# A change to a kernel

A Trainium2 kernel in Tile. Each change is traced through the code before it is run; then its result is given, and at the end why.

## The inputs

From the reference program:

~~~python
D_MODEL = 1024
BATCH = 1
SEQ = 128
DEPTH = 2
DEC_BATCH = 1
DEC_SEQ = 1024
PAST_LEN = 256
GRID_W = 64
N_MIXERS = 2
N_GLA_LAYERS = (DEPTH + N_MIXERS - 1) // N_MIXERS
N_FNET_LAYERS = DEPTH // N_MIXERS
GLA_HEADS = 4
GLA_QK = D_MODEL // 2
GLA_V = D_MODEL
GLA_DK = GLA_QK // GLA_HEADS
GLA_DV = GLA_V // GLA_HEADS
GATE_RANK = 16
GATE_TAU = 16.0
CHUNK = 64
GLA_IN = 2 * GLA_QK + 2 * GLA_V + 2 * GATE_RANK
FNET_GROUPS = 4
FNET_GW = D_MODEL // FNET_GROUPS
FFN_DIM = 2816
CONV_W = 3
EPS = 1e-6
kernel_name = "hybrid_gla_fnet_diffusion_step"
_drawn_inputs = setup_inputs
def setup_inputs(seed: int = 0) -> dict:
    key = jax.random.key(seed)
    ks = jax.random.split(key, 24)
    f32 = jnp.float32
    nrm = lambda k, shape, s: jax.random.normal(k, shape, f32) * s
    D = D_MODEL
    return {
        'x_prompt': nrm(ks[0], (BATCH, SEQ, D), 1.0),
        'x_sample': nrm(ks[1], (DEC_BATCH, DEC_SEQ, D), 1.0),
        'state_gla': nrm(ks[2], (DEC_BATCH, N_GLA_LAYERS, 2, GLA_HEADS, GLA_DK, GLA_DV), 0.5),
        'c': nrm(ks[3], (DEC_BATCH, D), 1.0),
        'c_ctx': nrm(ks[4], (D,), 1.0),
        'norm_mix_g': 1.0 + nrm(ks[5], (DEPTH, D), 0.02),
        'norm_ffn_g': 1.0 + nrm(ks[6], (DEPTH, D), 0.02),
        'w_mod': nrm(ks[7], (DEPTH, D, 6 * D), 0.5 * D ** -0.5),
        'b_mod': nrm(ks[8], (DEPTH, 6 * D), 0.02),
        'gla_w_in': nrm(ks[9], (N_GLA_LAYERS, D, GLA_IN), D ** -0.5),
        'gla_w_g2': nrm(ks[10], (N_GLA_LAYERS, 2, GATE_RANK, GLA_QK), GATE_RANK ** -0.5),
        'gla_b_g': nrm(ks[11], (N_GLA_LAYERS, 2, GLA_QK), 0.1),
        'gla_norm_g': 1.0 + nrm(ks[12], (N_GLA_LAYERS, GLA_DV), 0.02),
        'gla_w_o': nrm(ks[13], (N_GLA_LAYERS, GLA_V, D), GLA_V ** -0.5),
        'fnet_w_in': nrm(ks[14], (N_FNET_LAYERS, D, D), D ** -0.5),
        'fnet_w_o': nrm(ks[15], (N_FNET_LAYERS, D, D), D ** -0.5),
        'ffn_w_up': nrm(ks[16], (DEPTH, D, 2 * FFN_DIM), D ** -0.5),
        'ffn_conv_w': nrm(ks[17], (DEPTH, CONV_W, FFN_DIM), CONV_W ** -0.5),
        'ffn_conv_b': nrm(ks[18], (DEPTH, FFN_DIM), 0.02),
        'ffn_w_down': nrm(ks[19], (DEPTH, FFN_DIM, D), FFN_DIM ** -0.5),
        'final_norm_g': 1.0 + nrm(ks[20], (D,), 0.02),
    }
def setup_inputs(seed=0):
    import zlib
    import numpy as np
    out = dict(_drawn_inputs(seed))
    spreads = {}
    factors = {'state_gla': 8.0,
     'norm_ffn_g': 7.225,
     'gla_norm_g': 8.0,
     'ffn_conv_b': 8.0,
     'final_norm_g': 2.946}
    for name, (base, spread) in spreads.items():
        noise = np.random.default_rng([zlib.crc32(name.encode()), seed]).standard_normal(out[name].shape)
        drawn = base * np.exp(spread * noise) if base else spread * noise
        out[name] = __import__('jax').numpy.asarray(drawn.astype(out[name].dtype))
    for name, factor in factors.items():
        out[name] = (out[name] * factor).astype(out[name].dtype)
    return out
~~~

## The kernel

This version passes the check below. Parts that the changes do not touch are left out, as marked.

~~~python
import numpy as np
import concourse.bass as bass
import concourse.tile as tile
from concourse import mybir
F32 = mybir.dt.float32
F32R = mybir.dt.float32r
I32 = mybir.dt.int32
U8 = mybir.dt.uint8
AF = mybir.ActivationFunctionType
ALU = mybir.AluOpType
PSUM = bass.MemoryType.PSUM
DRAM = bass.MemoryType.DRAM
P = 128
D = 1024
KT = D // P
LAT = 1024
CTX = 128
T = LAT + CTX
CH = 384
NCH = 3
FFN = 2816
NF = FFN // P
H = 4
EPS = 1e-6
TAU = 16.0
LEVELS = (64, 32, 16, 8, 4, 2, 1)
NP2 = 258 + 256
EXP_SET = "natural_log_exp_and_others"
DBG = None
def trunk(tc, a, o):
    nc = tc.nc
    V, S, G, PE = nc.vector, nc.scalar, nc.gpsimd, nc.tensor
    from contextlib import ExitStack
    ctx = ExitStack()
    con = ctx.enter_context(tc.tile_pool(name="con", bufs=1))
    sb = ctx.enter_context(tc.tile_pool(name="sb", bufs=1))
    pp = ctx.enter_context(tc.tile_pool(name="pp", bufs=1, space=PSUM))
    dr = ctx.enter_context(tc.tile_pool(name="dr", bufs=1, space=DRAM))
    def page(name, dt=F32):
        return sb.tile([P, 2 * T], dt, tag="u", bufs=14, name=name)
    def t15(name, dt=F32):
        return sb.tile([P, CH], dt, tag="t", bufs=5, name=name)
    def t30(name, dt=F32):
        return sb.tile([P, 2, CH], dt, tag="m3", bufs=5, name=name)
    def mm_ps(name):
        return pp.tile([P, 512], F32, tag="mm", bufs=4, name=name)
    def at_ps(name):
        return pp.tile([P, 512], F32, tag="at", bufs=4, name=name)
    def cols(ch):
        return slice(ch * CH, (ch + 1) * CH)
    def parts(ch):
        return [(slice(0, CH), 0)] if ch < 2 else [(slice(0, LAT - 2 * CH), 0), (slice(LAT - 2 * CH, CH), 1)]
    def raw_w(src, n, name):
        raw = sb.tile([P, 1032], F32, tag="wr", bufs=2, name=name)
        nc.sync.dma_start(raw[:, :n], src)
        return raw
    def split(raw, n, name):
        hi = sb.tile([P, 1032], F32R, tag="wh", bufs=6, name=name + "h")
        lo = sb.tile([P, 1032], F32R, tag="wh", bufs=6, name=name + "l")
        S.activation(hi[:, :n], raw[:, :n], AF.Copy)
        G.tensor_tensor(lo[:, :n], raw[:, :n], hi[:, :n].bitcast(F32), op=ALU.subtract)
        return hi, lo
    def weight(src, n, name):
        with tc.high_priority():
            return split(raw_w(src, n, name), n, name)
    def mm3(ps, whl, xhl, first, last):
        (wh, wl), (xh, xl) = whl, xhl
        PE.matmul(ps, lhsT=wh, rhs=xh, start=first, stop=False)
        PE.matmul(ps, lhsT=wh, rhs=xl, start=False, stop=False)
        PE.matmul(ps, lhsT=wl, rhs=xh, start=False, stop=last)
    def const(name, shape, dt=F32, src=None):
        t = con.tile(shape, dt, name=name)
        if src is not None:
            nc.sync.dma_start(t, src)
        return t
    cs = const("cs", [P, KT, 32], src=a["cc"])
    sel = const("sel", [P, 8], src=a["sel"])
# ... lines 78 to 80 left out
    ident = const("ident", [P, P], src=a["ident"])
    bmod = const("bmod", [P, 2, 6, 8], src=a["bmod"])
    gains = const("gains", [P, 5, KT], src=a["gains"])
    b_g = const("b_g", [P, 2, H], src=a["b_g"])
# ... lines 85 to 88 left out
    mraw = sb.tile([P, 1032], F32, tag="wr", bufs=2, name="mraw")
    nc.sync.dma_start(mraw[:, :len(LEVELS) * P], a["mask"])
    V.tensor_copy(mask.rearrange("p l i -> p (l i)"), mraw[:, :len(LEVELS) * P])
    nones = const("nones", [P, P])
# ... lines 93 to 95 left out
    mean = const("mean", [P, 2])
    V.memset(mean, 1.0 / D)
    epsc = const("epsc", [P, 1])
    V.memset(epsc, EPS)
    reset = const("reset", [P, CH])
    V.memset(reset, 1.0)
    V.memset(reset.rearrange("p (c i) -> p c i", i=P)[:, :, 0:1], 0.0)
    modT = const("modT", [P, 2, 6, 8, 2])
    scA = const("scA", [P, 4, 8, 2])
    def mod_pair(l, jp, get):
        ps = at_ps(f"mod{l}{jp}")
        for k in range(KT):
            w = get(k)
            for g in range(4):
                PE.matmul(ps[32 * g:32 * g + 32, :], lhsT=cs[:, k, :], rhs=w[g],
                          start=(k == 0), stop=(k == KT - 1), tile_position=(0, 32 * g))
        row = sb.tile([P, 2, CH], F32, tag="m3", bufs=5, name=f"mrow{l}{jp}")
        row = row.rearrange("p a b -> p (a b)")[:, :512]
        S.activation(row, ps, AF.Copy)
        pt = at_ps(f"modt{l}{jp}")
        for s4 in range(4):
            PE.matmul(pt[:, s4 * 8:s4 * 8 + 8], lhsT=row[:, s4 * P:(s4 + 1) * P], rhs=sel, start=True, stop=True)
        pv = pt[:, :32].rearrange("p (s g c) -> p g s c", s=4, g=4)
        for jj in range(2):
            j = 2 * jp + jj
            bv = bmod[:, l, j, :].rearrange("p (g s) -> p g s", g=2)[:, :, :, None].to_broadcast([P, 2, 4, 2])
            V.tensor_tensor(modT[:, l, j].rearrange("p (g s) c -> p g s c", g=2),
                            pv[:, 2 * jj:2 * jj + 2], bv, op=ALU.add)
    def mod_ring(l, jp):
        def get(k):
            ws = [raw_w(a["wmod"][l, 2 * jp + jj, k], 1024, f"wm{l}{jp}{k}{jj}") for jj in range(2)]
            return [ws[g // 2][:, (g % 2) * 512:(g % 2) * 512 + 512] for g in range(4)]
        mod_pair(l, jp, get)
    def scale_of(i, l, j):
        V.scalar_tensor_tensor(scA[:, i], modT[:, l, j], 1.0, gains[:, i, :, None].to_broadcast([P, 8, 2]),
                               op0=ALU.add, op1=ALU.mult)
        return lambda m, c: scA[:, i, m, c:c + 1]
    def vec(l, j):
        return lambda m, c: modT[:, l, j, m, c:c + 1]
    def rstd(X, ch):
        acc = t15(f"acc{ch}")
        for m in range(KT):
            if m == 0:
                S.activation(acc, X(m, ch), AF.Square)
            else:
                sq = t15(f"sq{ch}")
                S.activation(sq, X(m, ch), AF.Square)
                V.tensor_tensor(acc, acc, sq, op=ALU.add)
        ps = at_ps(f"var{ch}")
        for c in range(3):
            PE.matmul(ps[:, 2 * c:2 * c + 2], lhsT=acc[:, c * P:(c + 1) * P], rhs=mean, start=True, stop=True)
        v = sb.tile([P, 3, 4], F32, tag="nw", bufs=2, name=f"nw{ch}")
        half, y, w = (v[:, :, i] for i in range(3))
        V.tensor_scalar(w, ps[:, :6].rearrange("p (c two) -> p c two", two=2)[:, :, 0], EPS, None, op0=ALU.add)
        V.tensor_scalar(half, w, 0.5, None, op0=ALU.mult)
        V.tensor_scalar(y.bitcast(I32), w.bitcast(I32), 1, None, op0=ALU.logical_shift_right)
        V.tensor_scalar(y.bitcast(I32), y.bitcast(I32), -1, 0x5F3759DF, op0=ALU.mult, op1=ALU.add)
        for _ in range(3):
            V.tensor_tensor(w, y, y, op=ALU.mult)
# ... lines 155 to 162 left out
    def norm_split(X, ch, A, B, Hp):
        pr = rstd(X, ch)
        for m in range(KT):
            hi, lo = Hp[m][:, ch * CH:(ch + 1) * CH], Hp[m][:, T + ch * CH:T + (ch + 1) * CH]
            u = t15(f"u{ch}")
            for s, c in parts(ch):
                V.scalar_tensor_tensor(u[:, s], X(m, ch)[:, s], A(m, c), pr[:, s], op0=ALU.mult, op1=ALU.mult)
                S.activation(hi[:, s], u[:, s], AF.Identity, bias=B(m, c))
                V.scalar_tensor_tensor(lo[:, s], u[:, s], B(m, c), hi[:, s].bitcast(F32),
                                       op0=ALU.add, op1=ALU.subtract)
    def xpages(name):
        pages = [page(f"{name}{i}") for i in range(4)]
        def X(m, ch):
            return pages[m // 2][:, (m % 2) * T + ch * CH:(m % 2) * T + (ch + 1) * CH]
        def whole(m):
            return pages[m // 2][:, (m % 2) * T:(m % 2) * T + T]
        return pages, X, whole
    def load_x(pages, src):
        for i in range(4):
            nc.sync.dma_start(pages[i].rearrange("p (m t) -> p m t", m=2),
                              src[2 * i:2 * i + 2].rearrange("m p t -> p m t"))
    def hcol(Hp, k, ch):
        return Hp[k][:, ch * CH:(ch + 1) * CH], Hp[k][:, T + ch * CH:T + (ch + 1) * CH]
    xp, X, _ = xpages("x")
    load_x(xp, a["xT"])
    def get0(k):
        w = page(f"wm0_{k}")
        nc.sync.dma_start(w[:, :2048].rearrange("p (j n) -> p j n", j=2), a["wmod"][0, 0:2, k].rearrange("j p n -> p j n"))
        return [w[:, g * 512:(g + 1) * 512] for g in range(4)]
    mod_pair(0, 0, get0)
    Hp = [page(f"h{k}", F32R) for k in range(KT)]
    A, B = scale_of(0, 0, 1), vec(0, 0)
    for ch in range(NCH):
        norm_split(X, ch, A, B, Hp)
    W3 = sb.tile([P, 2, 512], F32R, tag="w4", bufs=1, name="W3")[:96]
    w3r = sb.tile([P, 1032], F32, tag="wr", bufs=2, name="w3r")
    nc.sync.dma_start(w3r[:96, :1024], a["wg2"])
    w3f = W3.rearrange("p z n -> p (z n)")
    S.activation(w3f, w3r[:96, :1024], AF.Copy)
    V.tensor_tensor(w3f[64:96], w3r[64:96, :1024], w3f[64:96].bitcast(F32), op=ALU.subtract)
    def proj(whl, evict, n=P, name="pj"):
        for ch in range(NCH):
            ps = mm_ps(f"{name}{ch}")
            for k in range(KT):
                mm3(ps[:n, :CH], [w[:, k * n:(k + 1) * n] for w in whl], hcol(Hp, k, ch), k == 0, k == KT - 1)
            evict(ch, ps)
    G3 = sb.tile([P, T], F32R, tag="g4", bufs=1, name="G3")[:96]
    def ev_glr(ch, ps):
        S.activation(G3[:, cols(ch)], ps[:96, :CH], AF.Copy)
        V.tensor_tensor(G3[32:64, cols(ch)], ps[32:64, :CH], G3[32:64, cols(ch)].bitcast(F32), op=ALU.subtract)
    proj(weight(a["wglr"], KT * 96, "wglr"), ev_glr, n=96, name="glr")
    ot_dram = [dr.tile([2, P, T], F32, name=f"ot{h}") for h in range(3)]
    FB = T
    def gla_qk(h):
        qk = page(f"qk{h}")
        proj(weight(a["wqkvr"][h, 1], 1024, f"wk{h}"),
             lambda ch, ps: V.tensor_copy(qk[:, cols(ch)], ps[:, :CH]), name="pk")
        proj(weight(a["wqkvr"][h, 0], 1024, f"wq{h}"),
             lambda ch, ps: S.activation(qk[:, T + ch * CH:T + (ch + 1) * CH], ps[:, :CH], AF.Copy,
                                         scale=float(P) ** -0.5), name="pq")
        return qk
    def gla_gates(h):
        bb = page(f"bb{h}")
        for ch in range(NCH):
            for z in range(2):
                ps = mm_ps(f"lg{z}")
                PE.matmul(ps[:, :CH], lhsT=W3[:, z, h * P:(h + 1) * P], rhs=G3[:, cols(ch)], start=True, stop=True)
                e, m = t15("ge"), t15("gm")
                bias = b_g[:, z, h:h + 1]
                S.activation(e, ps[:, :CH], AF.Abs, bias=bias)
                V.tensor_scalar(m, ps[:, :CH], bias, 0.0, op0=ALU.add, op1=ALU.min)
                S.activation(e, e, AF.Exp, scale=-1.0)
                S.activation(e, e, AF.Ln, bias=1.0)
                V.tensor_tensor(m, m, e, op=ALU.subtract)
                out = bb[:, z * FB + ch * CH:z * FB + (ch + 1) * CH]
                if z == 0:
                    V.tensor_tensor_scan(out, reset, m, 0.0, op0=ALU.mult, op1=ALU.add)
                else:
                    V.tensor_tensor_scan(out[:, ::-1], reset, m[:, ::-1], 0.0, op0=ALU.mult, op1=ALU.add)
        return bb
    def gla_v(h):
        v = page(f"v{h}")
        whl = [weight(a["wqkvr"][h, 2 + i], 1024, f"wv{h}{i}") for i in range(2)]
        for c in range(9):
            ps = mm_ps(f"pv{c}")
            for k in range(KT):
                wh, wl = (w[:, (k % 4) * 256:(k % 4) * 256 + 256] for w in whl[k // 4])
                xh, xl = Hp[k][:, c * P:(c + 1) * P], Hp[k][:, T + c * P:T + (c + 1) * P]
                mm3(ps[:, :256], (xh, xl), (wh, wl), k == 0, k == KT - 1)
            S.activation(v[:, c * 256:(c + 1) * 256], ps[:, :256], AF.Copy)
        return v
    def gla_r(h):
        r = page(f"r{h}")
        for i in range(2):
            proj(weight(a["wqkvr"][h, 4 + i], 1024, f"wr{h}{i}"),
                 lambda ch, ps: S.activation(r[:, i * T + ch * CH:i * T + (ch + 1) * CH], ps[:, :CH], AF.Copy),
                 name="pr")
        with tc.tile_critical():
            S.activation(r, r, AF.Silu)
            S.preload_act_table_set(EXP_SET)
        return r
    def view(t, off, *dims):
        return bass.AP(tensor=t.tensor, offset=t.offset + off, ap=[list(t.ap[0]), *[list(d) for d in dims]])
    def new_state(z, h, ps):
        st = sb.tile([P, 256], F32, tag="sb", bufs=5, name="ns")
        V.tensor_copy(st, ps[:, :256])
        nc.sync.dma_start(o["state"][z, h], st)
    def khat(qk, bb, z, cg):
        e = t15("ke")
        ref = view(bb, z * FB + cg * CH + (P - 1 if z == 0 else 0), [P, 3], [0, P])
        b = bb[:, z * FB + cg * CH:z * FB + (cg + 1) * CH]
        V.tensor_tensor(e.rearrange("p (c i) -> p c i", i=P), ref, b.rearrange("p (c i) -> p c i", i=P), op=ALU.subtract)
        S.activation(e, e, AF.Exp, scale=1.0 / TAU)
        G.tensor_tensor(e, e, qk[:, cols(cg)], op=ALU.mult)
        ps = at_ps("kt")
        for c in range(3):
            PE.transpose(ps[:, c * P:(c + 1) * P], e[:, c * P:(c + 1) * P], ident)
        kt = sb.tile([P, CH], F32, tag="kt", bufs=2, name="kt")
        S.activation(kt, ps[:, :CH], AF.Copy)
        return kt
    def kv(kt, v, c):
        ps = at_ps("kv")
        PE.matmul(ps[:, :256], lhsT=kt[:, (c % 3) * P:(c % 3 + 1) * P], rhs=v[:, c * 256:(c + 1) * 256],
                  start=True, stop=True)
        return ps
    def attention(h, qk, bb, v, r):
        dec = sb.tile([P, 2, 9], F32, tag="dec", bufs=2, name="dec")
        S.activation(dec, view(bb, P - 1, [FB - P + 1, 2], [P, 9]), AF.Exp, scale=1.0 / TAU)
        sf = page(f"sf{h}")
        nc.sync.dma_start(sf[:, :256], a["state"][0, h])
        for cg in range(3):
            kt = khat(qk, bb, 0, cg)
            for c in range(3 * cg, 3 * cg + 3):
                if c == 7:
                    continue
                ps = kv(kt, v, c)
                if c == 8:
                    new_state(0, h, ps)
                else:
                    V.scalar_tensor_tensor(sf[:, (c + 1) * 256:(c + 2) * 256], sf[:, c * 256:(c + 1) * 256],
                                           dec[:, 0, c:c + 1], ps[:, :256], op0=ALU.mult, op1=ALU.add)
        s_b = sb.tile([P, 256], F32, tag="sb", bufs=5, name="sb")
        nc.sync.dma_start(s_b, a["state"][1, h])
        sbs = {7: s_b}
        for cg in (2, 1, 0):
            kt = khat(qk, bb, 1, cg)
            for c in range(3 * cg + 2, 3 * cg - 1, -1):
                if c == 0:
                    continue
                ps = kv(kt, v, c)
                if c == 8:
                    new_state(1, h, ps)
                else:
                    s_n = sb.tile([P, 256], F32, tag="sb", bufs=5, name="sb")
                    V.scalar_tensor_tensor(s_n, sbs[c], dec[:, 1, c:c + 1], ps[:, :256], op0=ALU.mult, op1=ALU.add)
                    sbs[c - 1] = s_n
            att = t15("A")
            ps = at_ps("lv")
            for c in range(3):
                s = cg * CH + c * P
                PE.matmul(ps[:, c * P:(c + 1) * P], lhsT=qk[:, s:s + P], rhs=qk[:, T + s:T + s + P], start=True, stop=True)
            S.activation(att, ps[:, :CH], AF.Copy, scale=2.0)
            for li, s in enumerate(LEVELS):
                nb = CH // (2 * s)
                base = cg * CH
                e, kq = t30("le"), t30("lkq")
                ref = view(bb, base + s - 1, [2 * s, nb], [FB + 1, 2], [0, s])
                if s > 1:
                    V.tensor_tensor(view(e, 0, [2 * s, nb], [s, 2], [1, s]), ref,
                                    view(bb, base, [2 * s, nb], [FB + s, 2], [1, s]), op=ALU.subtract)
                V.tensor_tensor(view(e, CH + s, [2 * s, nb], [-s, 2], [1, s]),
                                view(bb, base + s, [2 * s, nb], [FB - s, 2], [1, s]), ref, op=ALU.subtract)
                if s > 1:
                    S.activation(e, e, AF.Exp, scale=1.0 / TAU)
                    V.tensor_tensor(kq, e, view(qk, base, [T, 2], [1, CH]), op=ALU.mult)
                    kk, kb = kq, 0
                else:
                    S.activation(e[:, 1], e[:, 1], AF.Exp, scale=1.0 / TAU)
                    V.tensor_tensor(kq[:, 1], e[:, 1], qk[:, T + base:T + base + CH], op=ALU.mult)
                    kk, kb = qk, base
                ps = at_ps("lv")
                for c in range(3):
                    PE.matmul(ps[:, c * P:(c + 1) * P], lhsT=view(kk, kb + c * P, [1, P]),
                              rhs=kq[:, 1, c * P:(c + 1) * P], start=True, stop=True)
                V.copy_predicated(att.rearrange("p (c i) -> p c i", i=P),
                                  mask[:, li, None, :].to_broadcast([P, 3, P]),
                                  ps[:, :CH].rearrange("p (c i) -> p c i", i=P))
            qb = t30("qb")
            S.activation(qb, view(bb, cg * CH, [FB, 2], [1, CH]), AF.Exp, scale=1.0 / TAU)
            V.tensor_tensor(qb, qb, view(qk, T + cg * CH, [0, 2], [1, CH]), op=ALU.mult)
            po = [at_ps(f"o{d}") for d in range(2)]
            for d in range(2):
                for c in range(3):
                    cc = 3 * cg + c
                    out = po[d][:, c * P:(c + 1) * P]
                    PE.matmul(out, lhsT=v[:, cc * 256 + d * P:cc * 256 + (d + 1) * P], rhs=att[:, c * P:(c + 1) * P],
                              start=True, stop=(cc == 8))
                    if cc < 8:
                        PE.matmul(out, lhsT=sf[:, cc * 256 + d * P:cc * 256 + (d + 1) * P],
                                  rhs=qb[:, 0, c * P:(c + 1) * P], start=False, stop=False)
                        PE.matmul(out, lhsT=sbs[cc][:, d * P:(d + 1) * P],
                                  rhs=qb[:, 1, c * P:(c + 1) * P], start=False, stop=True)
            sq0, sq1 = t15("os0"), t15("os1")
            S.activation(sq0, po[0][:, :CH], AF.Square)
            S.activation(sq1, po[1][:, :CH], AF.Square)
            V.tensor_tensor(sq0, sq0, sq1, op=ALU.add)
            ps = at_ps("ov")
            PE.matmul(ps[:, :CH], lhsT=o256, rhs=sq0, start=True, stop=True)
            S.activation(sq1, ps[:, :CH], AF.Ln, bias=epsc[:, 0:1])
# ... lines 372 to 384 left out
    def split_ot(h, d, cg, src):
        if (h, d) not in ots:
            ots[h, d] = page(f"ot{h}{d}", F32R)
        hi = ots[h, d][:, cols(cg)]
        lo = ots[h, d][:, T + cg * CH:T + (cg + 1) * CH]
        S.activation(hi, src, AF.Copy)
        V.tensor_tensor(lo, src, hi.bitcast(F32), op=ALU.subtract)
    def load_ot(h):
        for cg in range(3):
            raw = t30("otr")
            nc.sync.dma_start(raw, ot_dram[h][:, :, cols(cg)].rearrange("d p t -> p d t"))
            for d in range(2):
                split_ot(h, d, cg, raw[:, d])
    def w_out(hs, X):
        gate = vec(0, 2)
        for m2 in range(4):
            whl = weight(a["gwo"][hs[0] // 2, m2], 1024, f"wo{hs[0]}{m2}")
            for mi in range(2):
                m = 2 * m2 + mi
                for ch in range(NCH):
                    ps = mm_ps(f"wo{ch}")
                    for k in range(4):
                        q = mi * 512 + k * P
                        t = ots[hs[k // 2], k % 2]
                        mm3(ps[:, :CH], [w[:, q:q + P] for w in whl],
                            (t[:, cols(ch)], t[:, T + ch * CH:T + (ch + 1) * CH]), k == 0, k == 3)
                    for s, c in parts(ch):
                        x = X(m, ch)[:, s]
                        V.scalar_tensor_tensor(x, ps[:, s], gate(m, c), x, op0=ALU.mult, op1=ALU.add)
    qk, bb = gla_qk(0), gla_gates(0)
    v = gla_v(0)
    for h in range(H):
        r = gla_r(h)
        attention(h, qk, bb, v, r)
        if h == 0:
            mod_ring(0, 1)
            mod_ring(0, 2)
        if h < 3:
            qk, bb = gla_qk(h + 1), gla_gates(h + 1)
            v = gla_v(h + 1)
    xp, X, Xw = xpages("x1")
    load_x(xp, a["xT"])
    load_ot(0)
    load_ot(1)
    w_out((0, 1), X)
    load_ot(2)
    w_out((2, 3), X)
    if DBG:
        DBG("gla", tc, X)
    def ffn(l, X):
        Hp = [page(f"fh{l}{k}", F32R) for k in range(KT)]
        A, B = scale_of(2 * l + 1, l, 4), vec(l, 3)
        for ch in range(NCH):
            norm_split(X, ch, A, B, Hp)
        gate = vec(l, 5)
        for fb in range(0, NF, 2):
            hid, wds = [], []
            for f in (fb, fb + 1):
                hd = page(f"hid{l}{f % 2}", F32R)
                hid.append(hd)
                wa = weight(a["wup"][l, f, 0], 1024, f"wa{l}_{f}")
                wg = weight(a["wup"][l, f, 1], 1024, f"wg{l}_{f}")
                w0, w1, w2 = (convw[:, l, i, f:f + 1] for i in range(3))
                for ch in range(NCH):
                    pa, pg = mm_ps("pa"), mm_ps("pg")
                    for w, ps in ((wa, pa), (wg, pg)):
                        for k in range(KT):
                            mm3(ps[:, :CH], [x[:, k * P:(k + 1) * P] for x in w], hcol(Hp, k, ch), k == 0, k == KT - 1)
                    t = t15("cv")
                    S.activation(t, pa[:, :CH], AF.Identity, bias=convb[:, l, f:f + 1], scale=w1)
                    av = pa[:, :CH].rearrange("p (r i) -> p r i", i=64)
                    tv = t.rearrange("p (r i) -> p r i", i=64)
                    V.scalar_tensor_tensor(tv[:, :, 1:], av[:, :, :-1], w0, tv[:, :, 1:], op0=ALU.mult, op1=ALU.add)
                    V.scalar_tensor_tensor(tv[:, :, :-1], av[:, :, 1:], w2, tv[:, :, :-1], op0=ALU.mult, op1=ALU.add)
                    if ch == 2:
                        b = LAT - 2 * CH + 64
                        V.scalar_tensor_tensor(t[:, b:b + 1], pa[:, b - 1:b], w0, t[:, b:b + 1], op0=ALU.mult, op1=ALU.add)
                        V.scalar_tensor_tensor(t[:, b - 1:b], pa[:, b:b + 1], w2, t[:, b - 1:b], op0=ALU.mult, op1=ALU.add)
                    S.activation(t, t, AF.Silu)
                    V.tensor_tensor(t, t, pg[:, :CH], op=ALU.mult)
                    hi, lo = hd[:, cols(ch)], hd[:, T + ch * CH:T + (ch + 1) * CH]
                    S.activation(hi, t, AF.Copy)
                    V.tensor_tensor(lo, t, hi.bitcast(F32), op=ALU.subtract)
            wds = [weight(a["wdn"][l, f], 1024, f"wd{l}_{f}") for f in (fb, fb + 1)]
            for ch in range(NCH):
                for m in range(KT):
                    ps = at_ps("pd")
                    for i in range(2):
                        mm3(ps[:, :CH], [x[:, m * P:(m + 1) * P] for x in wds[i]],
                            (hid[i][:, cols(ch)], hid[i][:, T + ch * CH:T + (ch + 1) * CH]), i == 0, i == 1)
                    for s, c in parts(ch):
                        x = X(m, ch)[:, s]
                        V.scalar_tensor_tensor(x, ps[:, s], gate(m, c), x, op0=ALU.mult, op1=ALU.add)
    ffn(0, X)
    if DBG:
        DBG("ffn0", tc, X)
    wprime = [dr.tile([KT, P, NP2], F32, name=f"wp{i}") for i in range(2)]
    def fold_weights():
        csh, csl = None, None
        for g in range(4):
            if g % 2 == 0:
                raw = raw_w(a["dft_c"], 516, f"dc{g}")
                cl = sb.tile([P, 1032], F32R, tag="wh", bufs=6, name=f"dcs{g}")
                S.activation(cl[:, :516], raw[:, :516], AF.Copy)
                G.tensor_tensor(cl[:, 516:], raw[:, :516], cl[:, :516].bitcast(F32), op=ALU.subtract)
            ws = [split(raw_w(a["fwinT"][g, i], 1024, f"fw{g}{i}"), 1024, f"fw{g}{i}") for i in range(2)]
            for f in range(KT):
                ps = mm_ps(f"wp{f}")
                for i in range(2):
                    mm3(ps[:, :258], [w[:, f * P:(f + 1) * P] for w in ws[i]],
                        (cl[:, i * 258:(i + 1) * 258], cl[:, 516 + i * 258:516 + (i + 1) * 258]), i == 0, i == 1)
                t = t15(f"wpt{f}")
                V.tensor_copy(t[:, :258], ps[:, :258])
                gg = g % 2
                wp = wprime[g // 2][f]
                nc.sync.dma_start(wp[:, gg * P:(gg + 1) * P], t[:, 0:P])
                nc.sync.dma_start(wp[:, 256 + gg:257 + gg], t[:, P:P + 1])
                nc.sync.dma_start(wp[:, 258 + gg * P:258 + (gg + 1) * P], t[:, 130:258])
    mod_ring(1, 0)
    mod_ring(1, 1)
    mod_ring(1, 2)
    fold_weights()
    xs_dram = dr.tile([KT, P, T], F32, name="xs")
    A, B = scale_of(2, 1, 1), vec(1, 0)
    hp = [page(f"fn{i}") for i in range(4)]
    for ch in range(NCH):
        pr = rstd(X, ch)
        for m in range(KT):
            hv = hp[m // 2][:, (m % 2) * T + ch * CH:(m % 2) * T + (ch + 1) * CH]
            for s, c in parts(ch):
                V.scalar_tensor_tensor(hv[:, s], X(m, ch)[:, s], A(m, c), pr[:, s], op0=ALU.mult, op1=ALU.mult)
                S.activation(hv[:, s], hv[:, s], AF.Identity, bias=B(m, c))
    for i in range(4):
        nc.sync.dma_start(xs_dram[2 * i:2 * i + 2].rearrange("m p t -> p m t"), xp[i].rearrange("p (m t) -> p m t", m=2))
    fp = []
    for m in range(KT):
        u = hp[m // 2][:, (m % 2) * T:(m % 2) * T + T]
        f = page(f"fo{m}", F32R)
        d, s = t30("fd"), t30("fs")
        d, s = (x.rearrange("p a b -> p (a b)") for x in (d, s))
        V.tensor_tensor(d[:, :512], u[:, 0:512], u[:, 512:1024], op=ALU.subtract)
        G.tensor_tensor(s[:, :512], u[:, 0:512], u[:, 512:1024], op=ALU.add)
        w, w2 = t30("fw"), t30("fw2")
        w, w2 = (x.rearrange("p a b -> p (a b)") for x in (w, w2))
        V.tensor_copy(w[:, 0:1], d[:, 0:1])
# ... lines 530 to 534 left out
        G.tensor_copy(w[:, 640:768], u[:, LAT:T])
        V.tensor_tensor(w2[:, 0:255], d[:, 1:256], d[:, 257:512][:, ::-1], op=ALU.add)
        V.tensor_copy(w2[:, 255:256], d[:, 256:257])
        V.tensor_tensor(w2[:, 256:383], d[:, 513:640], d[:, 641:768][:, ::-1], op=ALU.add)
        V.tensor_copy(w2[:, 383:384], d[:, 640:641])
        for src, n, off in ((w, 768, 0), (w2, 384, 768)):
            S.activation(f[:, off:off + n], src[:, :n], AF.Copy)
            V.tensor_tensor(f[:, T + off:T + off + n], src[:, :n], f[:, off:off + n].bitcast(F32), op=ALU.subtract)
        fp.append(f)
    cos_rows = [0, 128, 256, 384, 512, 640]
    sin_rows = [768, 896, 1024, 384, 512, 640]
    nyq = sb.tile([P, T], F32R, tag="g4", bufs=1, name="nyq")
    V.memset(nyq.bitcast(F32), 0.0)
    nyq = nyq.rearrange("p (i j r) -> p i j r", i=6, j=2)
    pqs = []
    for pr_ in range(2):
        dat = [page(f"dat{i}", F32R) for i in range(3)]
        def dv(tt, typ, lohi, g):
            off = (tt % 2) * 1024 + typ * 512 + lohi * 256 + g * P
            return dat[tt // 2][:, off:off + P]
        for typ in range(2):
            rows = (cos_rows, sin_rows)[typ]
            n = (258, 256)[typ]
            pss = [(mm_ps if i < 4 else at_ps)(f"st{i}") for i in range(6)]
            for k2 in range(4):
                src = wprime[pr_][2 * k2:2 * k2 + 2, :, typ * 258:typ * 258 + n].rearrange("k p n -> p k n")
                with tc.high_priority():
                    raw = sb.tile([P, 1032], F32, tag="wr", bufs=2, name="wpr")
                    nc.sync.dma_start(raw[:, :2 * n].rearrange("p (k n) -> p k n", k=2), src)
                    whl = split(raw, 2 * n, "wp")
                for kk in range(2):
                    k = 2 * k2 + kk
                    for i in range(6):
                        mm3(pss[i][:, :n], (fp[k][:, rows[i]:rows[i] + P], fp[k][:, T + rows[i]:T + rows[i] + P]),
                            [w[:, kk * n:(kk + 1) * n] for w in whl], k == 0, k == KT - 1)
            for i in range(6):
                off = (i % 2) * 1024 + typ * 512
                hi, lo = dat[i // 2][:, off:off + 256], dat[i // 2][:, off + 256:off + 512]
                S.activation(hi, pss[i][:, :256], AF.Copy)
                V.tensor_tensor(lo, pss[i][:, :256], hi.bitcast(F32), op=ALU.subtract)
                if typ == 0:
                    src = pss[i][:, None, 256:258].to_broadcast([P, 3, 2])
                    nv = [nyq[:, i, j].rearrange("p (r c) -> p r c", r=3)[:, :, 2 * pr_:2 * pr_ + 2] for j in range(2)]
                    V.tensor_copy(nv[0], src)
                    V.tensor_tensor(nv[1], src, nv[0].bitcast(F32), op=ALU.subtract)
        pq = [page(f"pq{pr_}{i}", F32R) for i in range(3)]
        pqs.append(pq)
        def pqv(pq, g, typ, hl, half):
            i = (g * 2 + typ) * 4 + hl * 2 + half
            return pq[i // 6][:, (i % 6) * CH:(i % 6 + 1) * CH]
# ... lines 585 to 614 left out
    wny = sb.tile([P, D], F32R, tag="w4", bufs=1, name="wny")[:96]
    raw = sb.tile([P, 1032], F32, tag="wr", bufs=2, name="wnyr")
# ... lines 617 to 620 left out
    for m in range(KT):
        with tc.high_priority():
            raw = raw_w(a["fwo"][m], 1024, f"fo{m}")
            whl = [sb.tile([P, 1032], F32R, tag="wh", bufs=6, name=f"fw{i}") for i in range(2)]
# ... lines 625 to 635 left out
        for typ, ps in ((0, psA), (1, psB)):
# ... lines 637 to 667 left out
def _levels():
    i = np.arange(P)
    out = np.zeros((P, len(LEVELS), P), np.float32)
    for n, s in enumerate(LEVELS):
        b = i // (2 * s)
        h = (i // s) % 2
        out[:, n] = (b[:, None] == b[None]) & (h[:, None] != h[None])
    return out
def _dft():
# ... lines 677 to 681 left out
    dft_c = c.reshape(2, P, 258).transpose(1, 0, 2).reshape(P, 516)
    def cs(l, lp, L):
        ang = 2 * np.pi * ((l[:, None] * lp[None]) % L) / L
        return np.cos(ang), -np.sin(ang)
    def lay(x):
        return x.reshape(-1, P, x.shape[1]).transpose(1, 0, 2).reshape(P, -1)
# ... lines 688 to 709 left out
    sel = z((P, 8), np.float32)
# ... lines 711 to 725 left out
    def kmaj(x):
        return x.reshape(KT, P, -1).transpose(1, 0, 2).reshape(P, -1)
    tiles = z((H, 6, P, 1024), np.float32)
    for h in range(H):
        tiles[h, 0] = kmaj(w[:, h * P:(h + 1) * P])
        tiles[h, 1] = kmaj(w[:, 512 + h * P:512 + (h + 1) * P])
        v = kmaj(w[:, 1024 + h * 256:1024 + (h + 1) * 256])
        tiles[h, 2], tiles[h, 3] = v[:, :1024], v[:, 1024:]
# ... lines 734 to 759 left out
_OUTS = {"yT": (KT, P, T), "state": (2, H, P, 256)}
def build(arrays):
    import concourse.bacc as bacc
    nc = bacc.Bacc("TRN2", target_bir_lowering=False, num_devices=1)
    ins = {n: nc.dram_tensor(f"in_{n}", x.shape, mybir.dt.from_np(x.dtype), kind="ExternalInput").ap()
           for n, x in arrays.items()}
    outs = {n: nc.dram_tensor(f"out_{n}", s, F32, kind="ExternalOutput").ap() for n, s in _OUTS.items()}
    with tile.TileContext(nc) as tc:
        trunk(tc, ins, outs)
    return nc
def kernel(**inputs):
    from concourse.bass_utils import run_bass_kernel_spmd
    arrays = layouts(inputs)
    nc = build(arrays)
    r = run_bass_kernel_spmd(nc, [{f"in_{n}": x for n, x in arrays.items()}], core_ids=[0])
    y = r.results[0]["out_yT"].reshape(D, T).T
    st = r.results[0]["out_state"].reshape(1, 1, 2, H, P, 256)
    return (np.ascontiguousarray(y[LAT:]).reshape(1, CTX, D), np.ascontiguousarray(y[:LAT]).reshape(1, LAT, D), np.ascontiguousarray(st))
~~~

## The check

Each version is built for the chip and then run in the instruction-level simulator with its race detector on. The run must end, and the outputs must be finite and agree with the reference within bounds. A version can fail by a data race, a semaphore race, a deadlock, NaN or inf, wrong values, a read of memory that it has not written, or a refusal by the build. The simulator fills memory that was never written with NaN and refuses most reads of bytes that still belong to an earlier tile. Tile gives a tile its slot at its first write; tiles of one tag take their slots in the order in which the code first writes them, while other ready work may be reordered; a deadlock over slots is found when the kernel is built. The race detector takes semaphore waits and drains, with what follows from them, as order. Queue order serves between TensorE's matmuls and transposes, except in the row-tile case below; on another engine it does not order a compute instruction's write after an earlier compute instruction's read, whatever the distance. It also counts as data races, when nothing orders them, two engines on one PSUM bank and 32-partition quadrant, reads included; two matmuls from different row tiles of one tiling mode into one bank and quadrant; and two Pool instructions in which different Q7 cores both read or both write the same 16 partitions, the cores being counted from each operand's start partition. A wait on an engine's compute instruction covers its earlier compute instructions. Most reads of SBUF or PSUM bytes last written under another tensor's name are refused, padding included.

## Change 1, to the kernel above

~~~diff
--- before.py
+++ after.py
@@ -1,3 +1,4 @@
+from contextlib import ExitStack, contextmanager
 import numpy as np
 import concourse.bass as bass
 import concourse.tile as tile
@@ -30,7 +31,6 @@
 def trunk(tc, a, o):
     nc = tc.nc
     V, S, G, PE = nc.vector, nc.scalar, nc.gpsimd, nc.tensor
-    from contextlib import ExitStack
     ctx = ExitStack()
     con = ctx.enter_context(tc.tile_pool(name="con", bufs=1))
     sb = ctx.enter_context(tc.tile_pool(name="sb", bufs=1))
@@ -41,9 +41,9 @@
     def t15(name, dt=F32):
         return sb.tile([P, CH], dt, tag="t", bufs=5, name=name)
     def t30(name, dt=F32):
-        return sb.tile([P, 2, CH], dt, tag="m3", bufs=5, name=name)
+        return sb.tile([P, 2, CH], dt, tag="m3", bufs=4, name=name)
     def mm_ps(name):
-        return pp.tile([P, 512], F32, tag="mm", bufs=4, name=name)
+        return pp.tile([P, 512], F32, tag="mm", bufs=3, name=name)
     def at_ps(name):
         return pp.tile([P, 512], F32, tag="at", bufs=4, name=name)
     def cols(ch):
@@ -102,30 +102,45 @@
     V.memset(reset.rearrange("p (c i) -> p c i", i=P)[:, :, 0:1], 0.0)
     modT = const("modT", [P, 2, 6, 8, 2])
     scA = const("scA", [P, 4, 8, 2])
-    def mod_pair(l, jp, get):
-        ps = at_ps(f"mod{l}{jp}")
-        for k in range(KT):
-            w = get(k)
-            for g in range(4):
-                PE.matmul(ps[32 * g:32 * g + 32, :], lhsT=cs[:, k, :], rhs=w[g],
-                          start=(k == 0), stop=(k == KT - 1), tile_position=(0, 32 * g))
-        row = sb.tile([P, 2, CH], F32, tag="m3", bufs=5, name=f"mrow{l}{jp}")
-        row = row.rearrange("p a b -> p (a b)")[:, :512]
-        S.activation(row, ps, AF.Copy)
-        pt = at_ps(f"modt{l}{jp}")
-        for s4 in range(4):
-            PE.matmul(pt[:, s4 * 8:s4 * 8 + 8], lhsT=row[:, s4 * P:(s4 + 1) * P], rhs=sel, start=True, stop=True)
-        pv = pt[:, :32].rearrange("p (s g c) -> p g s c", s=4, g=4)
-        for jj in range(2):
-            j = 2 * jp + jj
-            bv = bmod[:, l, j, :].rearrange("p (g s) -> p g s", g=2)[:, :, :, None].to_broadcast([P, 2, 4, 2])
-            V.tensor_tensor(modT[:, l, j].rearrange("p (g s) c -> p g s c", g=2),
-                            pv[:, 2 * jj:2 * jj + 2], bv, op=ALU.add)
-    def mod_ring(l, jp):
-        def get(k):
-            ws = [raw_w(a["wmod"][l, 2 * jp + jj, k], 1024, f"wm{l}{jp}{k}{jj}") for jj in range(2)]
-            return [ws[g // 2][:, (g % 2) * 512:(g % 2) * 512 + 512] for g in range(4)]
-        mod_pair(l, jp, get)
+    def mod_steps(l, js, get):
+        for j in js:
+            ps = pp.tile([P, 256], F32, tag="md", bufs=1, name=f"mod{l}{j}")
+            for k in range(KT):
+                w = get(l, j, k)
+                for g in range(4):
+                    PE.matmul(ps[32 * g:32 * g + 32, :], lhsT=cs[:, k, :], rhs=w[:, g * 256:(g + 1) * 256],
+                              start=(k == 0), stop=(k == KT - 1), tile_position=(0, 32 * g))
+                yield
+            row = t15(f"mrow{l}{j}")
+            S.activation(row[:, :256], ps, AF.Copy)
+            pt = pp.tile([P, 256], F32, tag="md", bufs=1, name=f"modt{l}{j}")
+            for h in range(2):
+                PE.matmul(pt[:, h * 8:h * 8 + 8], lhsT=row[:, h * P:(h + 1) * P], rhs=sel, start=True, stop=True)
+            bv = bmod[:, l, j, :].rearrange("p (g s) -> p g s", s=2)[:, :, :, None].to_broadcast([P, 4, 2, 2])
+            V.tensor_tensor(modT[:, l, j].rearrange("p (g s) c -> p g s c", s=2),
+                            pt[:, :16].rearrange("p (s g c) -> p g s c", s=2, g=4), bv, op=ALU.add)
+            yield
+    def mod_tile(l, j, k):
+        w = sb.tile([P, D], F32, tag="wm", bufs=1, name=f"wm{l}{j}{k}")
+        nc.sync.dma_start(w, a["wmod"][l, j, k])
+        return w
+    queue = []
+    def tick(n=1):
+        for _ in range(n):
+            while queue:
+                try:
+                    next(queue[0])
+                    break
+                except StopIteration:
+                    queue.pop(0)
+    def finish():
+        while queue:
+            tick()
+    @contextmanager
+    def later(n):
+        tc.cur_priority = tc.cur_priority + n
+        yield
+        tc.cur_priority = tc.cur_priority - n
     def scale_of(i, l, j):
         V.scalar_tensor_tensor(scA[:, i], modT[:, l, j], 1.0, gains[:, i, :, None].to_broadcast([P, 8, 2]),
                                op0=ALU.add, op1=ALU.mult)
@@ -185,11 +200,16 @@
         return Hp[k][:, ch * CH:(ch + 1) * CH], Hp[k][:, T + ch * CH:T + (ch + 1) * CH]
     xp, X, _ = xpages("x")
     load_x(xp, a["xT"])
-    def get0(k):
-        w = page(f"wm0_{k}")
-        nc.sync.dma_start(w[:, :2048].rearrange("p (j n) -> p j n", j=2), a["wmod"][0, 0:2, k].rearrange("j p n -> p j n"))
-        return [w[:, g * 512:(g + 1) * 512] for g in range(4)]
-    mod_pair(0, 0, get0)
+    def first_tiles(l, j, k):
+        if k % 2 == 0:
+            w = page(f"wm{j}{k}")
+            nc.sync.dma_start(w[:, :2048].rearrange("p (k n) -> p k n", k=2),
+                              a["wmod"][l, j, k:k + 2].rearrange("k p n -> p k n"))
+            first_tiles.w = w
+        return first_tiles.w[:, (k % 2) * 1024:(k % 2 + 1) * 1024]
+    queue.append(mod_steps(0, (1, 0), first_tiles))
+    finish()
+    queue.append(mod_steps(0, (2, 3, 4, 5), mod_tile))
     Hp = [page(f"h{k}", F32R) for k in range(KT)]
     A, B = scale_of(0, 0, 1), vec(0, 0)
     for ch in range(NCH):
@@ -206,6 +226,7 @@
             for k in range(KT):
                 mm3(ps[:n, :CH], [w[:, k * n:(k + 1) * n] for w in whl], hcol(Hp, k, ch), k == 0, k == KT - 1)
             evict(ch, ps)
+            tick()
     G3 = sb.tile([P, T], F32R, tag="g4", bufs=1, name="G3")[:96]
     def ev_glr(ch, ps):
         S.activation(G3[:, cols(ch)], ps[:96, :CH], AF.Copy)
@@ -250,6 +271,8 @@
                 xh, xl = Hp[k][:, c * P:(c + 1) * P], Hp[k][:, T + c * P:T + (c + 1) * P]
                 mm3(ps[:, :256], (xh, xl), (wh, wl), k == 0, k == KT - 1)
             S.activation(v[:, c * 256:(c + 1) * 256], ps[:, :256], AF.Copy)
+            if c % 3 == 2:
+                tick()
         return v
     def gla_r(h):
         r = page(f"r{h}")
@@ -264,7 +287,7 @@
     def view(t, off, *dims):
         return bass.AP(tensor=t.tensor, offset=t.offset + off, ap=[list(t.ap[0]), *[list(d) for d in dims]])
     def new_state(z, h, ps):
-        st = sb.tile([P, 256], F32, tag="sb", bufs=5, name="ns")
+        st = sb.tile([P, 256], F32, tag="sb", bufs=4, name="ns")
         V.tensor_copy(st, ps[:, :256])
         nc.sync.dma_start(o["state"][z, h], st)
     def khat(qk, bb, z, cg):
@@ -301,7 +324,7 @@
                 else:
                     V.scalar_tensor_tensor(sf[:, (c + 1) * 256:(c + 2) * 256], sf[:, c * 256:(c + 1) * 256],
                                            dec[:, 0, c:c + 1], ps[:, :256], op0=ALU.mult, op1=ALU.add)
-        s_b = sb.tile([P, 256], F32, tag="sb", bufs=5, name="sb")
+        s_b = sb.tile([P, 256], F32, tag="sb", bufs=4, name="sb")
         nc.sync.dma_start(s_b, a["state"][1, h])
         sbs = {7: s_b}
         for cg in (2, 1, 0):
@@ -313,7 +336,7 @@
                 if c == 8:
                     new_state(1, h, ps)
                 else:
-                    s_n = sb.tile([P, 256], F32, tag="sb", bufs=5, name="sb")
+                    s_n = sb.tile([P, 256], F32, tag="sb", bufs=4, name="sb")
                     V.scalar_tensor_tensor(s_n, sbs[c], dec[:, 1, c:c + 1], ps[:, :256], op0=ALU.mult, op1=ALU.add)
                     sbs[c - 1] = s_n
             att = t15("A")
@@ -325,25 +348,25 @@
             for li, s in enumerate(LEVELS):
                 nb = CH // (2 * s)
                 base = cg * CH
-                e, kq = t30("le"), t30("lkq")
+                e = t30("le")
                 ref = view(bb, base + s - 1, [2 * s, nb], [FB + 1, 2], [0, s])
                 if s > 1:
-                    V.tensor_tensor(view(e, 0, [2 * s, nb], [s, 2], [1, s]), ref,
+                    G.tensor_tensor(view(e, 0, [2 * s, nb], [s, 2], [1, s]), ref,
                                     view(bb, base, [2 * s, nb], [FB + s, 2], [1, s]), op=ALU.subtract)
                 V.tensor_tensor(view(e, CH + s, [2 * s, nb], [-s, 2], [1, s]),
                                 view(bb, base + s, [2 * s, nb], [FB - s, 2], [1, s]), ref, op=ALU.subtract)
                 if s > 1:
                     S.activation(e, e, AF.Exp, scale=1.0 / TAU)
-                    V.tensor_tensor(kq, e, view(qk, base, [T, 2], [1, CH]), op=ALU.mult)
-                    kk, kb = kq, 0
+                    G.tensor_tensor(e[:, 0], e[:, 0], qk[:, base:base + CH], op=ALU.mult)
+                    kk, kb = e, 0
                 else:
                     S.activation(e[:, 1], e[:, 1], AF.Exp, scale=1.0 / TAU)
-                    V.tensor_tensor(kq[:, 1], e[:, 1], qk[:, T + base:T + base + CH], op=ALU.mult)
                     kk, kb = qk, base
+                V.tensor_tensor(e[:, 1], e[:, 1], qk[:, T + base:T + base + CH], op=ALU.mult)
                 ps = at_ps("lv")
                 for c in range(3):
                     PE.matmul(ps[:, c * P:(c + 1) * P], lhsT=view(kk, kb + c * P, [1, P]),
-                              rhs=kq[:, 1, c * P:(c + 1) * P], start=True, stop=True)
+                              rhs=e[:, 1, c * P:(c + 1) * P], start=True, stop=True)
                 V.copy_predicated(att.rearrange("p (c i) -> p c i", i=P),
                                   mask[:, li, None, :].to_broadcast([P, 3, P]),
                                   ps[:, :CH].rearrange("p (c i) -> p c i", i=P))
@@ -414,14 +437,13 @@
     qk, bb = gla_qk(0), gla_gates(0)
     v = gla_v(0)
     for h in range(H):
-        r = gla_r(h)
+        with later(400):
+            r = gla_r(h)
         attention(h, qk, bb, v, r)
-        if h == 0:
-            mod_ring(0, 1)
-            mod_ring(0, 2)
         if h < 3:
             qk, bb = gla_qk(h + 1), gla_gates(h + 1)
             v = gla_v(h + 1)
+    finish()
     xp, X, Xw = xpages("x1")
     load_x(xp, a["xT"])
     load_ot(0)
@@ -465,6 +487,7 @@
                     hi, lo = hd[:, cols(ch)], hd[:, T + ch * CH:T + (ch + 1) * CH]
                     S.activation(hi, t, AF.Copy)
                     V.tensor_tensor(lo, t, hi.bitcast(F32), op=ALU.subtract)
+                    tick()
             wds = [weight(a["wdn"][l, f], 1024, f"wd{l}_{f}") for f in (fb, fb + 1)]
             for ch in range(NCH):
                 for m in range(KT):
@@ -475,6 +498,7 @@
                     for s, c in parts(ch):
                         x = X(m, ch)[:, s]
                         V.scalar_tensor_tensor(x, ps[:, s], gate(m, c), x, op0=ALU.mult, op1=ALU.add)
+    queue.append(mod_steps(1, range(6), mod_tile))
     ffn(0, X)
     if DBG:
         DBG("ffn0", tc, X)
@@ -500,9 +524,7 @@
                 nc.sync.dma_start(wp[:, gg * P:(gg + 1) * P], t[:, 0:P])
                 nc.sync.dma_start(wp[:, 256 + gg:257 + gg], t[:, P:P + 1])
                 nc.sync.dma_start(wp[:, 258 + gg * P:258 + (gg + 1) * P], t[:, 130:258])
-    mod_ring(1, 0)
-    mod_ring(1, 1)
-    mod_ring(1, 2)
+    finish()
     fold_weights()
     xs_dram = dr.tile([KT, P, T], F32, name="xs")
     A, B = scale_of(2, 1, 1), vec(1, 0)
~~~

### Trace

**1. Hunks, in order.**
- Imports move to the top and `contextmanager` is added.
- SBUF tag `m3` goes from 5 to 4 bufs; PSUM tag `mm` from 4 to 3.
- `mod_pair` and `mod_ring` become the generator `mod_steps`: new PSUM tag `md` ([P,256], bufs 1) for `ps` and `pt`, `row` from tag `t`, new `modT` index map. New: `mod_tile` (SBUF tag `wm`, [P,1024], bufs 1), `tick`, `finish`, `later`.
- `first_tiles` loads j=1,0 through `u` pages; j=2..5 of layer 0 are queued.
- `tick()` is added in `proj` and `gla_v`.
- Tag `sb` goes from 5 to 4 bufs in three places.
- Level loop: `kq` is dropped, the products go in place into `e`, and two ops move to GpSimd.
- `gla_r` runs under `later(400)`; `finish()` follows the heads.
- `tick()` is added in `ffn`; layer 1 is queued before `ffn(0, X)` and finished before `fold_weights`.

**2. PSUM space.** Each tile is padded to a bank: `mm` 3 + `at` 4 + `md` 1 = 8 banks, against 4 + 4 = 8 before. It fits.

**3. SBUF space, per partition.** `m3` drops 2·384·4 = 3072 B, `sb` drops 256·4 = 1024 B, `wm` adds 1024·4 = 4096 B. The net change is 0 B, and `row` reuses tag `t`.

**4. Tag `mm` with 3 slots: are more than three `mm` tiles ever live together?**
- `proj`, `gla_v`, `w_out` and `fold_weights` each evict a tile before a later one needs its slot.
- `ffn` holds two, `pa` and `pg`.
- The FNet stage is unchanged by the diff and reads `pss = [(mm_ps if i < 4 else at_ps)(f"st{i}") for i in range(6)]`. So `st0`..`st3` are four tiles of tag `mm`.

**5. The FNet loop by hand, pr_=0, typ=0, n=258.** The loops are `for k2 in range(4)`, `for kk in range(2)`, `for i in range(6)`, with `mm3(pss[i][:, :n], ..., k == 0, k == KT - 1)`.
- k=0: `st0`, `st1`, `st2` are first written and take slots 0, 1, 2. `st3` finds no free slot.
- A slot frees when `st0` is released, after `S.activation(hi, pss[i][:, :256], AF.Copy)` and the following vector reads, which need its k=7 matmuls.
- Other ready work may be reordered, so `st0`'s k=1..7 are not held merely by standing after `st3`'s k=0 in the code. The question is whether they can get their weights while `st3` has not started.

**6. The weights in that loop.** Each k2 calls `split(raw, 2 * n, "wp")`, which takes `hi` and `lo` from tag `wh`, bufs 6.
- k2=0 takes two slots, k2=1 two more, k2=2 the last two. All six are in use.
- k2=3 needs two further slots, so an earlier pair must be released.
- `mm3` reads `wh` and `wl` of `whl` as the second operand pair: `rhs=xh`, `rhs=xl`, `rhs=xh`. Every pair is read by all six i, `st3` included.
- The k2=0 pair is read by `st3` at k=0,1; the k2=1 pair at k=2,3; the k2=2 pair at k=4,5. None is released until `st3` runs.
- The cycle: `st3` k=0 needs an `mm` slot; that needs release of `st0`, `st1` or `st2`; each needs its k=6,7 matmuls; those need the k2=3 pair; that needs a `wh` slot; that needs `st3`'s reads. No ordering breaks it.
- With 4 slots all six accumulators are live and the k2=0 pair frees after k=1, which agrees with the passing constant. With 3, this is a slot deadlock, certain on every schedule and found at build.

**7. Tag `md`, one slot.** `ps` is read by `S.activation(row[:, :256], ps, AF.Copy)` and then released. `pt` takes the slot, reads `row` from SBUF, and is released after the `modT` add. The next j's `ps` follows. The chain has no cycle. `wm` is released after the four matmuls of its k, which need only `ps` and `cs`.

**8. Flags and banks in `mod_steps`.** The four g matmuls write partitions 32g..32g+32 as column tiles `(0, 32 * g)`, same row tile, each with `start=(k == 0)`. The Trainium skill, "PSUM — Partial Sum Buffer", states that groups in different quadrants of one bank are independent, and warns that two open groups in one quadrant clear each other's bits. The bank belongs to `md` alone, so interleaved `mm` and `at` matmuls do not touch it. The two `pt` matmuls are complete groups at columns 0..8 and 8..16; only `pt[:, :16]` is read.

**9. Index map.** Group g covers features 256g..256g+256 and h picks the half, so the feature tile is m = 2g + h. `pt` column is h·8 + 2g + c, read as `(s g c)` with s=2, g=4. The output `(g s)` with s=2 gives m = 2g + s. For g=3, h=1: features 896..1024, m=7. `sel` is built in `layouts`, left out; its printed use as `rhs=sel` with 8 columns is the same shape.

**10. `modT` writes before reads.** `scale_of(0, 0, 1)` and `vec(0, 0)` follow the first `finish()`. j=2 is read in `w_out` and j=3,4,5 in `ffn(0)`, after the second `finish()`. Layer 1 is read after the third. Layer 0's queue has 4·9 = 36 steps, drained by ticks or by `finish()`.

**11. `u` pages at the start.** Four x pages plus 2·4 = 8 weight pages make 12 of 14. Columns 0..2048 are written and only those are read. They release before the `Hp` pages need the slots.

**12. Tag `sb`, 4 slots.** At cg=2: `ns`, `s_b` (7), `ns`, `sbs[6]`, `sbs[5]`; the `ns` tiles leave with their DMAs. At cg=1: `sbs[5]`, `[4]`, `[3]`, `[2]` are four live tiles, and `[7]`, `[6]` free after cg=2's `po` matmuls, which do not depend on cg=1. At cg=0: `[2]`, `[1]`, `[0]`. Four is enough.

**13. Tag `m3`, 4 slots.** The FNet fold holds `d`, `s`, `w`, `w2`: four. The level loop holds one `e`, then `qb`. Lines of `attention` and the FNet tail are left out.

**14. Level loop.** For s=64, nb=3: the GpSimd subtract writes `e[:, 0]` offsets 0..383 and the vector subtract writes `e[:, 1]` offsets 384..767. The multiplies match the old `view(qk, base, [T, 2], [1, CH])` half by half. For s=1 only `e[:, 1]` is written and read, with `kk = qk`. The GpSimd operands `e`, `bb`, `qk` are all SBUF, all starting at partition 0, so each core keeps its own 16 partitions. The two GpSimd ops are separated by the Exp that Tile synchronises.

**15. `later(400)`.** It changes priority only; `tc.cur_priority` is not defined in printed lines. Ticks inside `gla_r` come before its critical section.

**16. Forecast.** The one certain fault is the `mm`/`wh` slot cycle of steps 5 and 6. It is met when the kernel is built, ahead of anything the simulator could report. Space fits and no illegal operand was found. A deadlock is expected.

Verdict before the run: it deadlocks (chance of passing: 4 in 100).

### Result

The version deadlocked.

~~~text
DeadlockException: Deadlock detected!
Tile wph_14172 (needed by I-14174, InstActivation from kernel.py::60) is waiting for a slot of tag 'wh' of pool 'sb' (bufs=6); all of that tag's slots are held by wph_14046, wph_14088, wph_14130, wpl_14047, wpl_14089, wpl_14131.
Tile wpr_14284 (needed by I-14285, InstDMACopy from kernel.py::585) is waiting for a slot of tag 'wr' of pool 'sb' (bufs=2); all of that tag's slots are held by wpr_14170, wpr_14242.
Tile st3_14041 (needed by I-14059, InstMatmult from kernel.py::68) is waiting for a slot of tag 'mm' of pool 'pp' (bufs=3); all of that tag's slots are held by st0_14038, st1_14039, st2_14040.
If the tiles on a line above must be live at the same time, raise bufs= for their tag or give some of them another tag.
  line 795, in kernel: nc = build(arrays)
  line 789, in build: with tile.TileContext(nc) as tc:
~~~

## Trying a fix

Steps 4 to 6 found it: `st3_14041` is the `mm` tile left waiting behind `st0_14038`, `st1_14039` and `st2_14040`; `wph_14172` is the k2=3 pair's `hi`, refused by the six held `wh` slots. The `wr` line, `wpr_14284`, follows from the stall.

~~~diff
--- before.py
+++ after.py
@@ -578,5 +578,5 @@
             rows = (cos_rows, sin_rows)[typ]
             n = (258, 256)[typ]
-            pss = [(mm_ps if i < 4 else at_ps)(f"st{i}") for i in range(6)]
+            pss = [(mm_ps if i < 3 else at_ps)(f"st{i}") for i in range(6)]
             for k2 in range(4):
                 src = wprime[pr_][2 * k2:2 * k2 + 2, :, typ * 258:typ * 258 + n].rearrange("k p n -> p k n")
~~~

Three accumulators take the three `mm` slots and three take `at` slots, of which there are four. All six can therefore start at k=0, and each weight pair frees its `wh` slots. PSUM stays at 3 + 4 + 1 = 8 banks, so `md` keeps its bank. The remaining risk is a left-out FNet line that holds four `mm` tiles, or a race or wrong value in the moved GpSimd operations that the build failure hid. A pass is likely. Chance of passing: 80 in 100.

The patched version passed the check.

The pass confirms that six live accumulators fit with three on `mm` and three on `at`. The patch cures the fault for the check, adds no order of its own and keeps every part of the change; it gives up one of the two `at` slots that this stage left spare. No other printed place needs mending. The run shows no second fault, tests no hunk alone, and was not made on a chip.

## Why change 1 failed

The rule comes from the code: accumulators that all read one stream of weights must be live together when the stream's tag cannot hold the whole stream. Here six accumulators share four weight pairs, and `wh` holds three. Before the change `bufs=4` on `mm` matched the four tiles that the `pss` line takes from that tag, which protected the unchanged line. The build itself finds such a cycle over slots.

On a chip. The build stops while the instructions are being ordered, so no program exists and nothing reaches a chip.

The trace in hindsight. Steps 4, 5 and 6 decided it, and they hold. The trace did not mention tag `wr`, whose wait follows from the same cycle. Step 9 rested on `sel`, built in left-out lines; step 13 on left-out lines of `attention` and the FNet tail; step 15 on the unprinted `tc.cur_priority`. The patched version differs only in the `pss` line, so for this check those doubts are settled, and the four slots of `sb` and of `m3` in steps 12 and 13 are enough.

To carry over. When a change lowers `bufs` of a tag, count the tiles of that tag that must be live together at every use, unchanged code included. Accumulators that share a streamed operand from another limited tag must all be live together when that tag cannot hold the whole stream.
